# A change to a kernel

A Trainium2 kernel in Tile for eight cores. Each change is traced through the code before it is run; then its result is given, and at the end why.

## The inputs

From the reference program:

~~~python
D_MODEL = 1024
BATCH = 1
SEQ = 1024
DEPTH = 1
GRID_W = 64
CTX_LEN = 256
D_MIX = D_MODEL
D_ATTN = D_MIX // 2
D_CONV = D_MIX - D_ATTN
HEAD_DIM = 64
N_HEADS = D_ATTN // HEAD_DIM
WIN_H = 8
WIN_W = 16
CONV_K = 3
ROPE_THETA = 10000.0
RMS_EPS = 1e-6
SPLIT_POINTS = (D_ATTN, 2 * D_ATTN, 3 * D_ATTN, 4 * D_ATTN,
                4 * D_ATTN + D_CONV, 4 * D_ATTN + 2 * D_CONV, 4 * D_ATTN + 3 * D_CONV)
D_IN = 4 * D_ATTN + 4 * D_CONV
kernel_name = "hybrid_natten_shortconv_dit_block"
_drawn_inputs = setup_float32
def setup_float32(seed: int = 0) -> dict:
    key = jax.random.key(0)
    ks = jax.random.split(key, 14)
    f32 = jnp.float32
    x = jax.random.normal(ks[0], (BATCH, SEQ, D_MODEL), f32)
    c = jax.random.normal(ks[1], (BATCH, D_MODEL), f32)
    ctx = jax.random.normal(ks[2], (BATCH, CTX_LEN, D_MODEL), f32)
    c_ctx = jax.random.normal(ks[3], (D_MODEL,), f32)
    w_ada = jax.random.normal(ks[4], (DEPTH, D_MODEL, 3 * D_MODEL), f32) * (0.5 * D_MODEL ** -0.5)
    b_ada = jax.random.normal(ks[5], (DEPTH, 3 * D_MODEL), f32) * 0.01
    norm_g = 1.0 + 0.1 * jax.random.normal(ks[6], (DEPTH, D_MODEL), f32)
    w_in = jax.random.normal(ks[7], (DEPTH, D_MODEL, D_IN), f32) * D_MODEL ** -0.5
    q_norm_g = 1.0 + 0.1 * jax.random.normal(ks[8], (DEPTH, HEAD_DIM), f32)
    k_norm_g = 1.0 + 0.1 * jax.random.normal(ks[9], (DEPTH, HEAD_DIM), f32)
    rpb = 0.1 * jax.random.normal(ks[10], (DEPTH, N_HEADS, 2 * WIN_H - 1, 2 * WIN_W - 1), f32)
    conv_w = jax.random.normal(ks[11], (DEPTH, CONV_K, D_CONV), f32) * CONV_K ** -0.5
    conv_b = 0.01 * jax.random.normal(ks[12], (DEPTH, D_CONV), f32)
    w_out = jax.random.normal(ks[13], (DEPTH, D_MIX, D_MODEL), f32) * D_MIX ** -0.5
    return {"x": x, "c": c, "ctx": ctx, "c_ctx": c_ctx, "w_ada": w_ada, "b_ada": b_ada,
            "norm_g": norm_g, "w_in": w_in, "q_norm_g": q_norm_g, "k_norm_g": k_norm_g,
            "rpb": rpb, "conv_w": conv_w, "conv_b": conv_b, "w_out": w_out}
def setup_float32(seed=0):
    import zlib
    import numpy as np
    out = dict(_drawn_inputs(seed))
    spreads = {}
    factors = {'ctx': 6.223,
     'b_ada': 7.052,
     'q_norm_g': 8.0,
     'k_norm_g': 8.0,
     'rpb': 50.423,
     'conv_b': 36.693}
    for name, (base, spread) in spreads.items():
        noise = np.random.default_rng([zlib.crc32(name.encode()), seed]).standard_normal(out[name].shape)
        drawn = base * np.exp(spread * noise) if base else spread * noise
        out[name] = __import__('jax').numpy.asarray(drawn.astype(out[name].dtype))
    for name, factor in factors.items():
        out[name] = (out[name] * factor).astype(out[name].dtype)
    return out
def setup_inputs():
    return {k: jnp.asarray(v).astype(jnp.bfloat16) for k, v in setup_float32(0).items()}
~~~

## The kernel

This version passes the check below.

~~~python
import contextlib
import ml_dtypes
import numpy as np
import concourse.bass as bass
from concourse import mybir
from concourse.libnrt import PhysicalAddress, get_dma_mask_from_physical, logical_to_physical_core_id
AF = mybir.ActivationFunctionType
ALU = mybir.AluOpType
AX = mybir.AxisListType
BF = mybir.dt.bfloat16
F32 = mybir.dt.float32
ALL8 = ("core_a", "core_b", "hbm")
NEG = -1e30
PADR = 8
KC0 = (0, 8, 24, 40)
KW = (24, 31, 31, 24)
def input_shard_spec():
    return {
        "c": (None, ALL8),
        "ctx": (None, ALL8, None),
        "c_ctx": (ALL8,),
        "w_ada": (None, ALL8, None),
        "rpb": (None, ALL8, None, None),
        "conv_w": (None, None, ALL8),
        "conv_b": (None, ALL8),
        "w_out": (None, None, ALL8),
    }
def _constants():
    ident = np.eye(128)
    perm = np.zeros((128, 128))
    for m in range(128):
        if (m // 16) % 2 == 0:
            perm[m + 16, m] = -1.0
        else:
            perm[m - 16, m] = 1.0
    ones = np.zeros((128, 128))
    ones[:64, :64] = 1.0 / 64
    ones[64:, 64:] = 1.0 / 64
    cb = np.concatenate([ident, perm, ones, ident[::-1]], 1)
    inv = 10000.0 ** (-np.arange(16) / 16.0)
    tab = np.ones((128, 2, 80))
    for p in range(128):
        d = p % 64
        f = d % 16
        if d < 32:
            ang = np.arange(16) * inv[f]
            tab[p, 0, 0:16], tab[p, 1, 0:16] = np.cos(ang), np.sin(ang)
        else:
            ang = np.arange(64) * inv[f]
            tab[p, 0, 16:80], tab[p, 1, 16:80] = np.cos(ang), np.sin(ang)
    rows, cols = np.arange(16), np.arange(64)
    rs = np.clip(rows - 4, 0, 8)
    cs = np.clip(cols - 8, 0, 48)
    qh = np.zeros((48, 16, 64))
    kh = np.zeros((48, 16, 64))
    for i in rows:
        qh[i, i, :] = 1.0
        bad = (rows < rs[i]) | (rows >= rs[i] + 8)
        kh[i, bad, :] = NEG
    for j in cols:
        b, ci = j // 16, j % 16
        r = 16 + 16 * (b % 2) + ci
        qh[r, :, j] = 1.0
        win = np.arange(KC0[b], KC0[b] + KW[b])
        bad = win[(win < cs[j]) | (win >= cs[j] + 16)]
        kh[r][:, bad] = NEG
    qh = qh.reshape(48, 2, 8, 4, 16).transpose(0, 1, 3, 2, 4)
    hot = np.concatenate([qh.reshape(48, 1024), kh.reshape(48, 1024)], 1)
    b16 = ml_dtypes.bfloat16
    return cb.astype(b16), tab.reshape(128, 160).astype(np.float32), hot.astype(b16)
def kernel(tc, ins, outs):
    nc = tc.nc
    V, S, T, G = nc.vector, nc.scalar, nc.tensor, nc.gpsimd
    out = outs[0][0]
    x = ins["x"][0]
    cb_np, tab_np, hot_np = _constants()
    cb_d = nc.inline_tensor(cb_np, name="c_mats")
    tab_d = nc.inline_tensor(tab_np, name="c_rope")
    hot_d = nc.inline_tensor(hot_np, name="c_hot")
    pad_d = nc.dram_tensor("rpb_pad", [31 * 31], BF)
    with (
        tc.sbuf_pool(name="sb", bufs=1) as sb,
        tc.sbuf_pool(name="wk", bufs=2) as wk,
        tc.manual_schedule(),
    ):
        cT = sb.tile([128, 2], BF, name="cT")
        wa = sb.tile([128, 2048], BF, name="wa")
        wg = sb.tile([128, 1024], BF, name="wg")
        xs = sb.tile([128, 1024], BF, name="xs")
        cx = sb.tile([32, 1024], BF, name="cx")
        w = sb.tile([128, 8, 8, 64], BF, name="w")
        vr = sb.tile([32, 128], BF, name="vr")
        vq = sb.tile([6, 128], BF, name="vq")
        cb = sb.tile([128, 512], BF, name="cb")
        tab = sb.tile([128, 2, 80], F32, name="tab")
        qt = sb.tile([112, 8, 128], BF, name="qt")
        kt_ = sb.tile([112, 16, 64], BF, name="kt_")
        prow = sb.tile([1, 961], BF, name="prow")
        toep = sb.tile([128, 2, 2, 372], BF, name="toep")
        wo = sb.tile([128, 8, 128], BF, name="wo")
        xres = sb.tile([128, 2, 4, 128], BF, name="xres")
        ident, perm, onesm, flip = (cb[:, i * 128 : i * 128 + 128] for i in range(4))
        mall = sb.tile([128, 8, 32], F32, name="mall")
        gall = sb.tile([128, 8], F32, name="gall")
        xall = [sb.tile([128, 8, 8, 32], BF, name=f"xall{c}") for c in range(5)]
        mixall = [sb.tile([128, 8, 4, 128], BF, name=f"mixall{t}") for t in range(2)]
        fin = [sb.tile([128, 8, 128], BF, name=f"fin{t}") for t in range(8)]
        shared = [mall, gall, *xall, *mixall, *fin]
        DEP = mybir.DependencyInfo(mybir.DependencyClass.Sync, mybir.DependencyReason.DATA)
        def after(inst, target):
            tc.add_manual_dep(inst.ins, target.ins.name, DEP, reason="load order")
        with tc.collective(
            replica_groups=[list(range(8))],
            shared_outs=[t[:] for t in shared],
            sems=7 + 18,
        ) as cc:
            nsem = iter(cc.sems)
            def gather(dst, src, **kw):
                s = next(nsem)
                pat = kw or {"repeat": "R p f -> S p R f"}
                inc = cc.remote_dma_broadcast_einops(dst, src, remote_sem=s, **pat)
                cc.wait_inc(s, inc, acquire=[dst])
            eps = sb.tile([128, 1], F32, name="eps")
            warm = sb.tile([128, 1], F32, name="warm")
            V.memset(eps[:], 1e-6)
            V.memset(vq[:], 0.0)
            onef = sb.tile([128, 128], F32, name="onef")
            V.memset(onef[:], 1.0)
            V.memset(prow[:], 0.0)
            S.dma_start(out=cT[:, 0:1], in_=ins["c"].rearrange("o k -> k o"))
            S.dma_start(out=cT[:, 1:2], in_=ins["c_ctx"].rearrange("(k o) -> k o", o=1))
            S.dma_start(out=wa[:, 0:1024], in_=ins["w_ada"][0][:, 0:1024])
            S.activation(warm[:], eps[:], AF.Exp)
            pid = nc.sync.partition_id()
            xsv = x.rearrange("(c r j) d -> r c j d", c=4, r=8)
            nc.sync.dma_start(out=xs[:], in_=xsv[bass.ds(pid, 1)].rearrange("o c j d -> (o c) j d"))
            nc.sync.dma_start(out=cb[:], in_=cb_d[:, :])
            nc.sync.dma_start(out=wa[:, 1024:2048], in_=ins["w_ada"][0][:, 1024:2048])
            G.dma_start(out=vr[0:24, :], in_=ins["b_ada"][0].rearrange("(t p) -> t p", p=128))
            G.dma_start(out=vr[24:32, :], in_=ins["norm_g"][0].rearrange("(t p) -> t p", p=128))
            G.dma_start(out=cx[:], in_=ins["ctx"][0])
            G.dma_start(out=vq[0:1, 0:64], in_=ins["q_norm_g"][:, :])
            G.dma_start(out=vq[0:1, 64:128], in_=ins["k_norm_g"][:, :])
            G.dma_start(out=vq[1:2, 0:64], in_=ins["k_norm_g"][:, :])
            G.dma_start(out=vq[2:5, 64:128], in_=ins["conv_w"][0])
            G.dma_start(out=vq[5:6, 0:64], in_=ins["conv_b"][:, :])
            wv = ins["w_in"][0].rearrange("(t p) (s r j) -> p t s r j", p=128, s=8, r=8)
            slot_of = (0, 1, 2, 3, 5, 4, 7, 6)
            def load_w(s):
                return nc.sync.dma_start(out=w[:, :, slot_of[s], :], in_=wv[:, :, s, bass.ds(pid, 1), :])
            nc.sync.dma_start(out=prow[0:1, PADR * 31 : (PADR + 15) * 31], in_=ins["rpb"][0].rearrange("o a b -> o (a b)"))
            for i in range(4):
                load_w(i)
            nc.sync.dma_start(out=pad_d.rearrange("(o f) -> o f", o=1), in_=prow[:])
            p1 = contextlib.ExitStack()
            ps = p1.enter_context(tc.psum_pool(name="ps1", bufs=1))
            A = ps.tile([128, 1024], F32, name="A", tag="s0")
            B = ps.tile([128, 1024], F32, name="B", tag="s1")
            mps = ps.tile([128, 512], F32, name="mps", tag="o")
            e = sb.tile([128, 2], F32, name="e")
            S.activation(e[:], cT[:], AF.Exp, scale=-1.0)
            S.activation(warm[:], eps[:], AF.Abs_reciprocal_sqrt)
            V.tensor_scalar_add(e[:], e[:], 1.0)
            V.reciprocal(e[:], e[:])
            sc = sb.tile([128, 2], BF, name="sc")
            V.tensor_mul(sc[:], e[:], cT[:])
            vps = ps.tile([128, 64], BF, name="vps", tag="c0")
            for t in range(16):
                T.matmul(mps[:, 2 * t : 2 * t + 2], wa[:, t * 128 : t * 128 + 128], sc[:], start=True, stop=True)
            ssq = sb.tile([128, 4], F32, name="ssq")
            junk = sb.tile([128, 512], BF, name="junk")
            junk2 = sb.tile([128, 1024], BF, name="junk2")
            S.activation(junk2[:, 0:512], xs[:, 0:512], AF.Square, accum_out=ssq[:, 0:1])
            V.scalar_tensor_tensor(
                junk[:], xs[:, 512:1024], 1.0, xs[:, 512:1024], op0=ALU.mult, op1=ALU.mult, accum_out=ssq[:, 1:2]
            )
            V.tensor_scalar(ssq[:, 2:3], ssq[:, 1:2], 1.0 / 1024, 1e-6, op0=ALU.mult, op1=ALU.add)
            rst = sb.tile([128, 2], F32, name="rst")
            S.activation(rst[:, 0:1], ssq[:, 0:1], AF.Abs_reciprocal_sqrt, bias=ssq[:, 2:3], scale=1.0 / 1024)
            S.activation(junk2[0:32, :], cx[:], AF.Square, accum_out=ssq[0:32, 3:4])
            S.activation(rst[0:32, 1:2], ssq[0:32, 3:4], AF.Abs_reciprocal_sqrt, bias=eps[0:32, :], scale=1.0 / 1024)
            V.tensor_scalar_mul(xs[:], xs[:], rst[:, 0:1])
            xps = ps.tile([128, 8, 128], BF, name="xps", tag="pt")
            for k in range(8):
                T.transpose(xps[:, k, :], xs[:, k * 128 : k * 128 + 128], ident)
            def warmup(n):
                for _ in range(n):
                    T.matmul(B[:, 0:512], ident, wa[:, 0:512], start=True, stop=True)
            T.transpose(vps[:, 0:32], vr[:], ident[0:32, 0:32])
            warmup(3)
            msb = sb.tile([128, 16, 2], F32, name="msb")
            V.tensor_copy(msb[:].rearrange("p t o -> p (t o)"), mps[:, 0:32])
            gather(mall[:], msb[:].rearrange("p t o -> p (t o)"))
            xc = [sb.tile([128, 8, 32], BF, name=f"xc{c}") for c in range(5)]
            def send_x(c):
                gather(xall[c][:].rearrange("p r k j -> p r (k j)"), xc[c][:].rearrange("p k j -> p (k j)"))
            for c in range(4):
                ev = V.tensor_copy(xc[c][:], xps[:, :, 32 * c : 32 * c + 32])
                send_x(c)
                if c == 0:
                    after(nc.sync.dma_start(out=tab[:].rearrange("p a b -> p (a b)"), in_=tab_d[:, :]), ev)
            vT = sb.tile([128, 64], F32, name="vT")
            V.tensor_copy(vT[:, 0:32], vps[:, 0:32])
            b8 = sb.tile([128, 24], F32, name="b8")
            V.tensor_scalar_mul(b8[:, 16:24], vT[:, 16:24], 0.125)
            msum = sb.tile([128, 16, 2], F32, name="msum")
            V.reduce_sum(msum[:].rearrange("p t o -> p (t o)"), mall[:].rearrange("p r f -> p f r"), axis=AX.X)
            V.tensor_tensor(msum[:], msum[:], vT[:, 0:16].unsqueeze(2).to_broadcast([128, 16, 2]), op=ALU.add)
            aT = sb.tile([128, 8, 2], F32, name="aT")
            shT = sb.tile([128, 8, 2], BF, name="shT")
            V.scalar_tensor_tensor(
                aT[:], msum[:, 8:16, :], 1.0, vT[:, 24:32].unsqueeze(2).to_broadcast([128, 8, 2]),
                op0=ALU.add, op1=ALU.mult,
            )
            V.tensor_copy(shT[:], msum[:, 0:8, :])
            ws = sb.tile([128, 8, 512], BF, name="ws")
            wc = sb.tile([128, 8, 128], BF, name="wc")
            wf = w[:].rearrange("p k s j -> p k (s j)")
            def scale_w(k, lo, hi, eng):
                eng.tensor_scalar_mul(ws[:, k, lo:hi], wf[:, k, lo:hi], aT[:, k, 0:1])
            def scale_wc(k, eng):
                eng.tensor_scalar_mul(wc[:, k, :], wf[:, k, 64:192], aT[:, k, 1:2])
            bia = sb.tile([128, 5], F32, name="bia")
            hb = sb.tile([128, 5], F32, name="hb")
            def bias_mm(dst, m):
                cols = wf[:, :, 64:192] if m == 4 else wf[:, :, m * 128 : m * 128 + 128]
                for k in range(8):
                    T.matmul(dst, cols[:, k, :], shT[:, k, m // 4 : m // 4 + 1], start=(k == 0), stop=(k == 7))
            for k in range(8):
                scale_w(k, 0, 128, V)
            warmup(2)
            bias_mm(mps[:, 64:65], 0)
            bias_mm(mps[:, 65:66], 1)
            bias_mm(mps[:, 66:67], 4)
            for k in range(8):
                S.activation(ws[:, k, 128:256], wf[:, k, 128:256], AF.Copy, scale=aT[:, k, 0:1])
            V.tensor_copy(bia[:, 0:2], mps[:, 64:66])
            V.tensor_copy(bia[:, 4:5], mps[:, 66:67])
            def proj(acc, m, c, ks=range(8)):
                last = None
                for k in ks:
                    last = T.matmul(
                        acc.rearrange("p (r j) -> p r j", r=8),
                        ws[:, k, m * 128 : m * 128 + 128],
                        xall[c][:, :, k, :],
                        start=(k == 0), stop=(k == 7),
                    )
                return last
            qn = sb.tile([128, 1024], BF, name="qn")
            H = [slice(0, 512), slice(512, 1024)]
            sq = [sb.tile([128, 512], BF, name=f"sq{i}") for i in range(3)]
            raw = [sb.tile([128, 512], BF, name=f"raw{i}") for i in range(3)]
            rs = [sb.tile([128, 512], BF, name=f"rs{i}") for i in range(3)]
            ra = [sb.tile([128, 512], BF, name=f"ra{i}") for i in range(2)]
            rb_ = [sb.tile([128, 512], BF, name=f"rb{i}") for i in range(2)]
            nat = "p (i c j) -> p i c j"
            def norm1(i, acc, n, b, npart):
                S.activation(raw[i][:, 0:n], acc, AF.Identity, bias=bia[:, b : b + 1])
                V.tensor_mul(sq[i][0:npart, 0:n], raw[i][0:npart, 0:n], raw[i][0:npart, 0:n])
            def norm2(i, ms, n, npart):
                T.matmul(ms[0:npart], onesm[0:npart, 0:npart], sq[i][0:npart, 0:n], start=True, stop=True)
                S.activation(rs[i][0:npart, 0:n], ms[0:npart], AF.Abs_reciprocal_sqrt, bias=eps[0:npart, :])
            def rope1(h):
                V.tensor_mul(
                    qn[:, H[h]].rearrange("p (c i j) -> p i c j", c=4, i=8),
                    raw[h][:].rearrange(nat, i=8, c=4), rs[h][:].rearrange(nat, i=8, c=4),
                )
                V.tensor_mul(ra[h][:], qn[:, H[h]], rope[0][:, H[h]])
                V.tensor_mul(rb_[h][:], qn[:, H[h]], rope[1][:, H[h]])
            def rope2(h, rp):
                T.matmul(rp[:], ident, ra[h][:], start=True, stop=False)
                T.matmul(rp[:], perm, rb_[h][:], start=False, stop=True)
            def rope3(h, rp):
                def put_k(op):
                    op(
                        kt_[0:64, h * 8 : h * 8 + 8, :].rearrange("p i (c j) -> p c i j", c=4),
                        rp[64:128, :].rearrange("p (c i j) -> p c i j", c=4, i=8),
                    )
                def put_q(op):
                    op(qt[0:64, 4 * h : 4 * h + 4, :].rearrange("p a b -> p (a b)"), rp[0:64, :])
                if h == 0:
                    put_q(S.copy)
                    put_k(S.copy)
                else:
                    put_k(V.tensor_copy)
                    put_q(V.tensor_copy)
            def pa(c):
                return proj(A[:, 256 * c : 256 * c + 256], 0, c)
            def pb(c):
                return proj(B[:, 256 * c : 256 * c + 256], 1, c)
            warmup(1)
            a0 = pa(0)
            pb(0)
            V.tensor_scalar_mul(cx[:], cx[:], rst[0:32, 1:2])
            cps = ps.tile([128, 8, 32], BF, name="cps", tag="c1")
            for k in range(8):
                T.transpose(cps[:, k, :], cx[:, k * 128 : k * 128 + 128], ident[0:32, 0:32])
            T.transpose(vps[:, 32:38], vq[:], ident[0:6, 0:6])
            V.tensor_copy(vT[:, 32:38], vps[:, 32:38])
            gg = sb.tile([128, 3], F32, name="gg")
            V.tensor_copy(gg[:, 0:1], vT[:, 32:33])
            V.tensor_scalar_mul(gg[0:64, 0:1], vT[0:64, 32:33], 0.125)
            V.scalar_tensor_tensor(gg[0:64, 1:2], vT[0:64, 32:33], 0.125, vT[0:64, 33:34], op0=ALU.mult, op1=ALU.mult)
            rope = []
            for a in range(2):
                r = sb.tile([128, 16, 64], BF, name=f"rope{a}")
                tg = sb.tile([128, 16], F32, name=f"tg{a}")
                V.tensor_scalar_mul(tg[:], tab[:, a, 0:16], gg[:, 0:1])
                rope.append((r[:].rearrange("p a b -> p (a b)"), tg))
            ev4 = V.tensor_copy(xc[4][:], cps[:])
            for h in range(2):
                for a in range(2):
                    r, tg = rope[a]
                    G.tensor_tensor(
                        r[:, h * 512 : h * 512 + 512].rearrange("p (c i j) -> p i c j", c=4, i=8),
                        tg[:, 8 * h : 8 * h + 8].unsqueeze(2).unsqueeze(3).to_broadcast([128, 8, 4, 16]),
                        tab[:, a, 16:80].rearrange("p (c j) -> p c j", c=4).unsqueeze(1).to_broadcast([128, 8, 4, 16]),
                        op=ALU.mult,
                    )
                if h == 0:
                    send_x(4)
            rope = [r for r, _ in rope]
            after(load_w(4), a0)
            load_w(5)
            after(load_w(6), ev4)
            load_w(7)
            nc.sync.dma_start(out=qt[64:112, :, :].rearrange("p a b -> p (a b)"), in_=hot_d[:, 0:1024])
            nc.sync.dma_start(out=kt_[64:112, :, :].rearrange("p a b -> p (a b)"), in_=hot_d[:, 1024:2048])
            for rb in range(2):
                for bi in range(2):
                    off = (PADR + (7, 3)[rb]) * 31 + (15, 7)[bi] - 7 * 31 - 15
                    src = bass.AP(tensor=pad_d, offset=off, ap=[[31, 8], [1, 16], [1, 372]])
                    nc.sync.dma_start(out=toep[:, rb, bi, :], in_=src)
            nc.sync.dma_start(out=wg[:], in_=ins["w_ada"][0][:, 2048:3072])
            wov = ins["w_out"][0].rearrange("(h r p) n -> h p r n", h=2, p=64)
            nc.sync.dma_start(out=wo[64:128, :, :], in_=wov[0])
            nc.sync.dma_start(out=wo[0:64, :, :], in_=wov[1])
            xrv = x.rearrange("(b i c j) (r n) -> b i j c r n", b=2, i=8, c=4, r=8)
            for rb in range(2):
                for b in range(4):
                    nc.sync.dma_start(out=xres[:, rb, b, :], in_=xrv[rb, :, :, b, bass.ds(pid, 1), :].rearrange("i j o n -> i j (o n)"))
            c1 = [sb.tile([128, 512], BF, name=f"c1{h}") for h in range(2)]
            d1 = [sb.tile([128, 512], BF, name=f"d1{h}") for h in range(2)]
            th = sb.tile([128, 1024], BF, name="th")
            tz = sb.tile([64, 1024], BF, name="tz")
            sz = sb.tile([128, 16, 64], BF, name="sz")
            szf = sz[:].rearrange("p a b -> p (a b)")
            wz = sb.tile([64, 1024], BF, name="wz")
            mix = sb.tile([128, 2, 4, 128], BF, name="mix")
            yb = [sb.tile([64, 512], BF, name=f"yb{h}") for h in range(2)]
            td = sb.tile([128, 1026], BF, name="td")
            hcb = sb.tile([128, 1], F32, name="hcb")
            dw = sb.tile([128, 3, 64], BF, name="dw")
            accs, ys = {}, {}
            def conv_prep():
                V.tensor_scalar_mul(hcb[0:64, :], vT[0:64, 37:38], 0.5)
                for i in range(3):
                    V.tensor_scalar(dw[64:128, i, :], ident[64:128, 64:128], vT[64:128, 34 + i : 35 + i], 0.5, op0=ALU.mult, op1=ALU.mult)
                V.memset(td[:, 0:1], 0.0)
                V.memset(td[:, 1025:1026], 0.0)
            def cd(m, h, q):
                if q == 0:
                    accs[m, h] = ps.tile([128, 512], F32, name=f"acc{m}{h}", tag=f"c{3 - m}")
                c = q // 2
                proj(accs[m, h][:, 256 * c : 256 * c + 256], m, 2 * h + c, range(4 * (q % 2), 4 * (q % 2) + 4))
            conv_prep()
            for k in range(8):
                scale_w(k, 384, 512, G)
            pa(1)
            norm1(0, A[:, H[0]], 512, 0, 128)
            pb(1)
            pa(2)
            ms0 = ps.tile([128, 512], F32, name="ms0", tag="pt")
            norm2(0, ms0, 512, 128)
            for k in range(8):
                scale_wc(k, V)
            vz = sb.tile([128, 16, 64], BF, name="vz")
            vzf = vz[:].rearrange("p a b -> p (a b)")
            S.activation(vzf[:, H[0]], B[:, H[0]], AF.Identity, bias=bia[:, 1:2])
            rope1(0)
            pa(3)
            norm1(1, A[:, H[1]], 512, 0, 128)
            pb(2)
            rp0 = ps.tile([128, 512], F32, name="rp0", tag="c0")
            rope2(0, rp0)
            rope3(0, rp0)
            ms1 = ps.tile([128, 512], F32, name="ms1", tag="pt")
            norm2(1, ms1, 512, 128)
            for k in range(8):
                scale_w(k, 256, 384, V)
            cacc = ps.tile([128, 512], F32, name="cacc", tag="c1")
            for k in range(8):
                T.matmul(
                    cacc[:, 0:256].rearrange("p (r j) -> p r j", r=8), wc[:, k, :], xall[4][:, :, k, :],
                    start=(k == 0), stop=(k == 7),
                )
            pb(3)
            V.tensor_mul(
                qn[:, H[1]].rearrange("p (c i j) -> p i c j", c=4, i=8),
                raw[1][:].rearrange(nat, i=8, c=4), rs[1][:].rearrange(nat, i=8, c=4),
            )
            norm1(2, cacc[:, 0:256], 256, 4, 64)
            V.tensor_mul(ra[1][:], qn[:, H[1]], rope[0][:, H[1]])
            V.tensor_mul(rb_[1][:], qn[:, H[1]], rope[1][:, H[1]])
            bcd = ps.tile([128, 512], F32, name="bcd", tag="o")
            bias_mm(bcd[:, 0:1], 2)
            bias_mm(bcd[:, 1:2], 3)
            S.activation(vzf[:, H[1]], B[:, H[1]], AF.Identity, bias=bia[:, 1:2])
            vcT = raw[2]
            msc = ps.tile([128, 512], F32, name="msc", tag="pt")
            norm2(2, msc[:, 0:256], 256, 64)
            S.activation(warm[:], eps[:], AF.Exp)
            cd(2, 0, 0)
            rp1 = ps.tile([128, 512], F32, name="rp1", tag="c0")
            rope2(1, rp1)
            for q in range(1, 4):
                cd(2, 0, q)
            kc = sb.tile([64, 256], BF, name="kc")
            V.scalar_tensor_tensor(kc[:], raw[2][0:64, 0:256], gg[0:64, 1:2], rs[2][0:64, 0:256], op0=ALU.mult, op1=ALU.mult)
            rope3(1, rp1)
            V.tensor_copy(bia[:, 2:4], bcd[:, 0:2])
            V.tensor_scalar_mul(hb[:, 2:4], bia[:, 2:4], 0.5)
            vwin = []
            for b in range(4):
                n = 4 * KW[b]
                t_ = sb.tile([64, 16 * 31], BF, name=f"vwin{b}")
                G.tensor_copy(
                    t_[:, 0 : 4 * n].rearrange("p (a b) -> p a b", a=16),
                    vz[0:64, :, KC0[b] : KC0[b] + KW[b]],
                )
                vwin.append(t_)
            vw = []
            vc = sb.tile([128, 128], BF, name="vc")
            def vwin_pe():
                vtp = ps.tile([128, 4, 256], BF, name="vtp", tag="pt")
                vcp = ps.tile([128, 128], BF, name="vcp", tag="o")
                for b in range(4):
                    n = 4 * KW[b]
                    for g in range(4):
                        T.transpose(vtp[0:n, b, g * 64 : g * 64 + 64], vwin[b][:, g * n : g * n + n], ident[0:64, 0:64])
                for g in range(2):
                    T.transpose(vcp[:, g * 64 : g * 64 + 64], vcT[64:128, g * 128 : g * 128 + 128], ident[64:128, 64:128])
                vw.extend((vtp, vcp))
            def vwin_ev():
                vtp, vcp = vw
                vw.clear()
                t_ = sb.tile([128, 4, 256], BF, name="vw")
                V.tensor_copy(t_[0:124, 1:3, :], vtp[0:124, 1:3, :])
                V.tensor_copy(t_[0:96, 0:4:3, :], vtp[0:96, 0:4:3, :])
                vw.extend(t_[:, b, :] for b in range(4))
                V.tensor_copy(vc[:], vcp[:])
            def ev_c(h):
                S.activation(c1[h][:], accs[2, h][:], AF.Identity, bias=bia[:, 2:3])
            def ev_d(h):
                S.activation(d1[h][:], accs[3, h][:], AF.Identity, bias=bia[:, 3:4])
            def ev_z(h):
                S.activation(tz[:, H[h]], accs[3, h][0:64, :], AF.Tanh, bias=hb[0:64, 3:4], scale=0.5)
            def conv_td(h):
                V.tensor_mul(td[:, 1 + h * 512 : 513 + h * 512], c1[h][:], d1[h][:])
            def conv_wz(h):
                V.scalar_tensor_tensor(wz[:, H[h]], tz[:, H[h]], 1.0, td[0:64, 1 + h * 512 : 513 + h * 512], op0=ALU.add, op1=ALU.mult)
            def conv1(h):
                y = ps.tile([128, 512], F32, name=f"y{h}", tag="c0")
                for i in range(3):
                    T.matmul(y[0:64, :], dw[64:128, i, :], td[64:128, i + h * 512 : i + h * 512 + 512], start=(i == 0), stop=(i == 2))
                ys[h] = y
            def ev_y(h):
                S.activation(yb[h][:], ys[h][0:64, :], AF.Identity, bias=hcb[0:64, :])
            def conv2(h):
                V.tensor_mul(
                    mix[0:64, h].rearrange("p c (i j) -> p i c j", i=8),
                    yb[h][:].rearrange("p (i c j) -> p i c j", i=8, c=4),
                    wz[:, H[h]].rearrange("p (i c j) -> p i c j", i=8, c=4),
                )
                gather(mixall[h][0:64].rearrange("p r c n -> p r (c n)"), mix[0:64, h].rearrange("p c n -> p (c n)"))
            def tanh_za(h):
                S.activation(th[64:128, H[h]], vzf[64:128, H[h]], AF.Tanh, scale=0.5)
            def silu_za(h):
                V.scalar_tensor_tensor(szf[64:128, H[h]], th[64:128, H[h]], 1.0, vzf[64:128, H[h]], op0=ALU.add, op1=ALU.mult)
            gsb = sb.tile([128, 8], F32, name="gsb")
            gcol = sb.tile([128, 1], F32, name="gcol")
            gid = sb.tile([128, 128], F32, name="gid")
            gbc = sb.tile([128, 128], BF, name="gbc")
            def gate_edge():
                gp = ps.tile([128, 512], F32, name="gp", tag="c1")
                for t in range(8):
                    T.matmul(gp[:, t : t + 1], wg[:, t * 128 : t * 128 + 128], sc[:, 0:1], start=True, stop=True)
                for m in (2, 3):
                    for k in range(8):
                        T.matmul(
                            gp[:, 6 + m : 7 + m], ws[:, k, m * 128 : m * 128 + 128], xall[2][:, 0, k, 0:1],
                            start=(k == 0), stop=(k == 7),
                        )
                V.tensor_add(gsb[:], gp[:, 0:8], b8[:, 16:24])
                gather(gall[:], gsb[:], rearrange="R p S -> S p R")
                edge = sb.tile([128, 2], F32, name="edge")
                V.tensor_add(edge[:], gp[:, 8:10], bia[:, 2:4])
                V.tensor_mul(td[:, 513:514], edge[:, 0:1], edge[:, 1:2])
            def gate2():
                V.reduce_sum(gcol[:], gall[:], axis=AX.X)
                V.tensor_scalar_mul(gid[:], ident, gcol[:])
            def gate3():
                gps = ps.tile([128, 512], F32, name="gps", tag="o")
                T.matmul(gps[:, 0:128], onef[:], gid[:], start=True, stop=True)
                V.tensor_copy(gbc[:], gps[:, 0:128])
                G.tensor_tensor(wo[:], wo[:], gbc[:].unsqueeze(1).to_broadcast([128, 8, 128]), op=ALU.mult)
            pes, pTs, ls, nms, sps = {}, {}, {}, {}, {}
            late, ops, ons, obs = {}, {}, {}, {}
            def geo(t):
                rb, b = t // 4, t % 4
                return rb, b, KW[b], 12 * KW[b]
            def score(t):
                rb, b, W, L = geo(t)
                sp = ps.tile([128, 1024], F32, name=f"sp{t}", tag=f"s{t % 2}")
                sps[t] = sp
                lat = sp[:, 512 - L : 512].rearrange("p (a b) -> p a b", a=12)
                T.matmul(lat, qt[:, t, :], kt_[:, 4 * rb : 4 * rb + 12, KC0[b] : KC0[b] + W], start=True, stop=False)
                tp = toep[:, rb, 0 if b == 0 else 1, :].rearrange("p (a b) -> p a b", a=12)[:, :, 0:W]
                T.matmul(lat, flip, tp, start=False, stop=True)
                T.matmul(sp[:, 512:768], qn[0:64, t * 128 : t * 128 + 128], kc[:], start=True, stop=True)
            def rowmax(t):
                _, _, _, L = geo(t)
                nms[t] = wk.tile([128, 1], F32, name="nm")
                V.reduce_max(nms[t][:], sps[t][:, 512 - L : 768], axis=AX.X, negate=True)
            def expo(t):
                _, _, _, L = geo(t)
                pes[t] = wk.tile([128, 640], BF, name="pe")
                ls[t] = sb.tile([128, 1], F32, name=f"l{t}")
                S.activation(pes[t][:, 0 : L + 256], sps[t][:, 512 - L : 768], AF.Exp, bias=nms[t][:], accum_out=ls[t][:])
            def flipP(t):
                _, _, W, L = geo(t)
                pt = late["pt"]
                for j in range(3):
                    T.transpose(pt[:, j, :], pes[t][:, 4 * W * j : 4 * W * j + 128], ident)
                for j in range(2):
                    T.transpose(pt[:, 3 + j, :], pes[t][:, L + 128 * j : L + 128 * j + 128], ident)
            def evacP(t):
                pTs[t] = wk.tile([128, 5, 128], BF, name="pT")
                S.copy(pTs[t][:], late["pt"][:])
            def value(t):
                rb, b, W, L = geo(t)
                late["o"] = ps.tile([128, 512], F32, name=f"ot{t}", tag="o")
                ot = late["o"][:, 0:64]
                for j in range(3):
                    g = rb + j
                    T.matmul(ot, pTs[t][0 : 4 * W, j, :], vw[b][0 : 4 * W, g * 64 : g * 64 + 64], start=(j == 0), stop=False)
                for j in range(2):
                    T.matmul(ot, pTs[t][:, 3 + j, :], vc[:, j * 64 : j * 64 + 64], start=False, stop=(j == 1))
            def normalise(t):
                V.reciprocal(ls[t][:], ls[t][:])
                ons[t] = wk.tile([128, 64], BF, name="on")
                V.tensor_scalar_mul(ons[t][:], late["o"][:, 0:64], ls[t][:])
            def flipO(t):
                late["oT"] = ps.tile([128, 1024], BF, name=f"oT{t}", tag="o" if t < 5 else "s0")
                T.transpose(late["oT"][64:128, 0:128], ons[t][:], ident)
            def mixing(t):
                rb, b, _, _ = geo(t)
                V.scalar_tensor_tensor(
                    mix[64:128, rb, b, :].rearrange("p (i j) -> p i j", i=8),
                    late["oT"][64:128, 0:128].rearrange("p (i j) -> p i j", i=8),
                    0.5, sz[64:128, 8 * rb : 8 * rb + 8, 16 * b : 16 * b + 16], op0=ALU.mult, op1=ALU.mult,
                )
                gather(mixall[rb][64:128, :, b, :], mix[64:128, rb, b, :])
            def outproj(t):
                rb, b, _, _ = geo(t)
                ops[t] = ps.tile([128, 512], F32, name=f"op{t}", tag=("c1", "c1", "c1", "c0", "c1", "s1", "c0", "c1")[t])
                for r in range(8):
                    T.matmul(ops[t][:, 0:128], mixall[rb][:, r, b, :], wo[:, r, :], start=(r == 0), stop=(r == 7))
            def final(t):
                rb, b, _, _ = geo(t)
                obs[t] = sb.tile([128, 128], BF, name=f"ob{t}")
                V.tensor_add(obs[t][:], ops[t][:, 0:128], xres[:, rb, b, :])
                if t < 3:
                    gather(fin[t][:], obs[t][:])
                    store(t, nc.sync)
            def store(t, queue):
                queue.dma_start(
                    out=out.rearrange("(b i c j) d -> b c i j d", b=2, i=8, c=4)[t // 4, t % 4],
                    in_=fin[t][:].rearrange("p r n -> p (r n)"),
                )
            def deliver(ts):
                sems = [next(nsem) for _ in ts]
                engines = [mybir.EngineType.Pool, mybir.EngineType.SP, mybir.EngineType.Activation]
                for arm in tc.SwitchCoreId(engines, n=512):
                    rank = arm.logical % 8
                    root = logical_to_physical_core_id(arm.logical - rank, arm.node_id_4)
                    pa = PhysicalAddress.from_phys(root, node_id=arm.node_id_4)
                    mask = get_dma_mask_from_physical(int(arm) % 128, root)
                    for t, sem in zip(ts, sems):
                        cc.remote_dma(
                            fin[t][:, rank, :], obs[t][:], remote_sem=sem,
                            pid=pa.pnc, routing_id=pa.rid, dma_engine_mask=mask,
                        )
                    if rank == 0:
                        for n, t in enumerate(ts):
                            cc.wait_inc(sems[n], 96, acquire=[fin[t][:]])
                            store(t, (nc.sync, nc.scalar)[n % 2])
            score(0)
            score(1)
            rowmax(0)
            ev_c(0)
            tanh_za(0)
            expo(0)
            tanh_za(1)
            rowmax(1)
            for q in range(2):
                cd(3, 0, q)
            vwin_pe()
            vwin_ev()
            silu_za(0)
            late["pt"] = ps.tile([128, 5, 128], BF, name="pt", tag="pt")
            pe = {
                0: [(cd, 3, 0, 2), (cd, 3, 0, 3), (gate_edge,)],
                1: [(cd, 2, 1, 0), (cd, 2, 1, 1)],
                2: [(conv1, 0), (cd, 2, 1, 2), (cd, 2, 1, 3)],
                3: [(cd, 3, 1, 0), (cd, 3, 1, 1)],
                4: [(cd, 3, 1, 2), (cd, 3, 1, 3), (outproj, 0)],
                5: [(conv1, 1), (outproj, 1)],
                6: [(outproj, 2)],
                7: [(outproj, 3)],
                8: [(outproj, 4)],
            }
            act = {
                1: [(ev_d, 0), (ev_z, 0)],
                2: [(ev_y, 0)],
                3: [(ev_c, 1)],
                4: [(ev_d, 1), (ev_z, 1)],
                5: [(ev_y, 1)],
            }
            dve = {
                1: [(conv_td, 0), (silu_za, 1)],
                2: [(conv_wz, 0), (gate2,)],
                3: [(conv2, 0)],
                5: [(conv_wz, 1)],
            }
            post = {4: [(conv_td, 1)], 5: [(conv2, 1)]}
            fins = {5: [(final, 0)], 6: [(final, 1)], 7: [(final, 2)], 8: [(final, 3)]}
            def run(jobs, i):
                for f, *a in jobs.get(i, ()):
                    f(*a)
            for i in range(9):
                if i + 2 < 8:
                    score(i + 2)
                if i == 3:
                    gate3()
                if i >= 1:
                    value(i - 1)
                    normalise(i - 1)
                if i + 1 < 8:
                    expo(i + 1)
                if i < 8:
                    flipP(i)
                    evacP(i)
                run(fins, i)
                if i + 2 < 8:
                    rowmax(i + 2)
                if True:
                    run(pe, i)
                    run(act, i)
                    run(dve, i)
                else:
                    run(act, i)
                    run(dve, i)
                    run(pe, i)
                if i >= 1:
                    flipO(i - 1)
                    mixing(i - 1)
                run(post, i)
            final(4)
            for t in range(5, 8):
                outproj(t)
                final(t)
            deliver((3, 4, 5, 6, 7))
            p1.close()
~~~

## The check

Each version is built for the chip and then run in the instruction-level simulator with its race detector on. The run must end, and the outputs must be finite and agree with the reference within bounds. A version can fail by a data race, a semaphore race, a deadlock, NaN or inf, wrong values, a read of memory that it has not written, or a refusal by the build. The simulator fills memory that was never written with NaN and refuses most reads of bytes that still belong to an earlier tile. Tile gives a tile its slot at its first write; tiles of one tag take their slots in the order in which the code first writes them, while other ready work may be reordered; a deadlock over slots is found when the kernel is built.

## Change 1, to the kernel above

~~~diff
--- before.py
+++ after.py
@@ -328,8 +328,8 @@
             nc.sync.dma_start(out=kt_[64:112, :, :].rearrange("p a b -> p (a b)"), in_=hot_d[:, 1024:2048])
             for rb in range(2):
                 for bi in range(2):
-                    off = (PADR + (7, 3)[rb]) * 31 + (15, 7)[bi] - 7 * 31 - 15
-                    src = bass.AP(tensor=pad_d, offset=off, ap=[[31, 8], [1, 16], [1, 372]])
+                    off = (PADR + (7, 3)[rb]) * 31 + (15, 7)[bi]
+                    src = bass.AP(tensor=pad_d, offset=off, ap=[[-31, 8], [-1, 16], [1, 372]])
                     nc.sync.dma_start(out=toep[:, rb, bi, :], in_=src)
             nc.sync.dma_start(out=wg[:], in_=ins["w_ada"][0][:, 2048:3072])
             wov = ins["w_out"][0].rearrange("(h r p) n -> h p r n", h=2, p=64)
@@ -514,14 +514,17 @@
                 sp = ps.tile([128, 1024], F32, name=f"sp{t}", tag=f"s{t % 2}")
                 sps[t] = sp
                 lat = sp[:, 512 - L : 512].rearrange("p (a b) -> p a b", a=12)
-                T.matmul(lat, qt[:, t, :], kt_[:, 4 * rb : 4 * rb + 12, KC0[b] : KC0[b] + W], start=True, stop=False)
-                tp = toep[:, rb, 0 if b == 0 else 1, :].rearrange("p (a b) -> p a b", a=12)[:, :, 0:W]
-                T.matmul(lat, flip, tp, start=False, stop=True)
+                T.matmul(lat, qt[:, t, :], kt_[:, 4 * rb : 4 * rb + 12, KC0[b] : KC0[b] + W], start=True, stop=True)
                 T.matmul(sp[:, 512:768], qn[0:64, t * 128 : t * 128 + 128], kc[:], start=True, stop=True)
             def rowmax(t):
-                _, _, _, L = geo(t)
+                rb, b, W, L = geo(t)
+                mx = wk.tile([128, 2], F32, name="mx")
                 nms[t] = wk.tile([128, 1], F32, name="nm")
-                V.reduce_max(nms[t][:], sps[t][:, 512 - L : 768], axis=AX.X, negate=True)
+                V.reduce_max(mx[:, 0:1], sps[t][:, 512:768], axis=AX.X)
+                lat = sps[t][:, 512 - L : 512].rearrange("p (a b) -> p a b", a=12)
+                tp = toep[:, rb, 0 if b == 0 else 1, :].rearrange("p (a b) -> p a b", a=12)[:, :, 0:W]
+                V.tensor_tensor_reduce(lat, lat, tp, 1.0, mx[:, 0:1], ALU.add, ALU.max, mx[:, 1:2])
+                V.tensor_scalar_mul(nms[t][:], mx[:, 1:2], -1.0)
             def expo(t):
                 _, _, _, L = geo(t)
                 pes[t] = wk.tile([128, 640], BF, name="pe")
~~~

### Trace

1. The hunks.
 - Hunk 1: the DRAM access pattern for the four `toep` loads. The offset loses `- 7 * 31 - 15` and the steps become `[[-31, 8], [-1, 16], [1, 372]]`. It touches `pad_d` (961 bf16), `toep` and the sync queue.
 - Hunk 2, `score`: the `flip` matmul is removed and the first matmul becomes `stop=True`. It touches the tags s0/s1, first bank.
 - Hunk 2, `rowmax`: a new `mx` tile in `wk` (two slots), a `reduce_max` over the context part, an in-place `tensor_tensor_reduce` on PSUM, and a negating multiply into `nms[t]`.

2. Hunk 1, values. Does each partition receive the row that the score needs? Formerly partition p = (i', j') held `pad[base - 232 + 31 i' + j' + f]`, since 7*31 + 15 = 232. `flip` is `ident[::-1]`, so output m took toep row 127 - m, where i' = 7 - i and j' = 15 - j. The sum gives `pad[base - 31 i - j + f]`. The new pattern starts at base and steps by -31 and -1, so partition (i, j) holds `pad[base - 31 i - j + f]`. Partition 0 holds base + f, a middle one (3, 5) base - 98 + f, and the last (7, 15) base - 232 + f. The query order in `qt` is i then j within a block (`"p (c i j)"` for each half), so p = 16 i + j on both sides. The orientation is correct without the flip.

3. Hunk 1, bounds. The four bases are:
 - rb 0: 15*31 + 15 = 480, and 15*31 + 7 = 472.
 - rb 1: 11*31 + 15 = 356, and 11*31 + 7 = 348.

 The lowest element read is 348 - 232 = 116 and the highest is 480 + 371 = 851. Both lie in 0..960, and `prow` writes all 961 elements to `pad_d`: a memset zeroes it, then rows 8..22 are loaded. The bytes covered are those of the old pattern, row for row.

4. Hunk 1, legality. Are negative steps allowed in a DMA source? The SBUF destination takes its partition from dim 0, and `toep[:, rb, bi, :]` does so. The source is DRAM, whose innermost run is still `[1, 372]`, so a descriptor still moves one contiguous 744-byte run per row; only the order of row starts is reversed. The Trainium skill does not say whether DMA takes a negative outer step. The printed code holds no check against it either. This stays an open builder risk: a bounds computation or an overlap tracker that assumes ascending steps would misjudge the range. The ordering with the store of `prow` into `pad_d` also relies on the tracked overlap. The store covers the whole tensor, so a correctly computed footprint meets it.

5. Hunk 2, `score`. With t = 0, W = 24 and L = 288, the matmul writes columns 224..511 in bank 0 of the tile. The context matmul writes 512..767, in bank 1. Each is now a single-instruction group. A dropped second matmul could leave the bias missing, but the bias arrives in `rowmax`, so the question moves there. For b = 1, L = 372 and the columns are 140..511; for t = 7, L = 288 again. The accumulation flags are consistent, since nothing later adds to these columns by matmul.

6. `rowmax`, operands. `lat` is fp32 in PSUM, shape [128, 12, W], contiguous. `tp` is bf16 in SBUF, row step 31, shape [128, 12, W]. The PSUM page of the Trainium skill limits a VectorE instruction to one tensor input from PSUM; here only `lat` is in PSUM. It also requires 4-byte writes to PSUM, and the output is fp32. Both patterns have two free dims. The pointer scalar `mx[:, 0:1]` and the accumulator `mx[:, 1:2]` are fp32 [128, 1] in SBUF, starting at partition 0 like everything else, so no quadrant split arises.

7. `rowmax`, meaning. The positional arguments read as out, in0, in1, scale 1.0, initial scalar, op0 add, op1 max, accumulator. Under that reading lat becomes (lat + tp) * 1.0 and the accumulator becomes max(context max, max of the sum). The old code took the maximum over 512 - L..767 of the biased scores, which is the same number. `nms` receives its negative, matching `negate=True`. Masked entries sit near -1e30 or -2e30, finite in fp32. The signature itself is not printed; the argument kinds fit this order.

8. In-place overlap. Could writing `lat` damage unread inputs? Input and output have the same address for each element, and a PSUM operand rules out the two-port mode with its split halves. Each element is read before its own result is written. No damage follows.

9. Same-engine ordering. `reduce_max` writes `mx[:, 0:1]`, which the next instruction reads as a scalar; the accumulator is then read by `tensor_scalar_mul`. The Vector page warns that the DRAIN does not make such a read safe; a semaphore is needed. These are ordinary tile accesses, and Tile generates the semaphores from tile accesses. Nothing is written raw here. The code order is write, read, write, read.

10. Order against `expo` and PE. `expo(t)` reads `sps[t][:, 512 - L : 768]` and must see the biased values. The code order is rowmax(0), expo(0), rowmax(1), then expo(1) in iteration 0. In iteration i, `rowmax(i + 2)` comes after `score(i + 2)` and before the next iteration's `expo(i + 2)`; the last is rowmax(7) in iteration 5 and expo(7) in iteration 6. The VectorE write lies inside the tile, so ScalarE waits for it by data dependence as well as for `nms[t]`. `score(i + 2)` takes the slot of `sp{i}` only after rowmax(i) and expo(i), both traced earlier. PE meanwhile writes the other s tag or other tags, which are other banks, so no collision arises.

11. Deadlock. The wait for `toep` moves from PE to VectorE. On the sync queue the loads ahead of toep wait for `a0` and `ev4`, and ev4 is a VectorE copy traced well before rowmax(0). `mx` alternates two slots, and the previous user of a slot is on the same engine, two calls back. No cycle appears. `flip` is left unread, and no wait depended on it beyond tile dependencies. The SBUF growth is two tiny slots.

12. Weighing. No wrong index, stale read or unordered pair was found. The riskiest new access is the in-place PSUM update that `expo` then reads, closed by `V.tensor_tensor_reduce(lat, lat, tp, ...)` standing between `score` and `expo` on the same tile. What remains open is the builder's acceptance of the negative DRAM steps and of the fused reduce with a pointer initial value; a refusal would come first if either is unsupported. The forecast is a pass, with refusal as the main alternative.

Verdict before the run: it passes the check (chance of passing: 66 in 100).

### Result

The version was refused by the build.

~~~text
ValueError: I-369: neuron-cc cannot compile the DMA traced at kernel.py:382. Its source access pattern on rpb_pad is [[-31, 8], [-1, 16], [1, 372]] ([step, count] in elements, after Bass reshaped it to match the other side), starting at element 480. Dim 0 has a step of -31, and only a later dim may step backwards through DRAM. Issue one DMA for each step of dim 0, or copy in forward order and reorder afterwards (a matmul with a flipped identity reverses the partitions of finite values).
~~~

## Trying a fix

The message refuses the first `toep` load: element 480 is (8 + 7) * 31 + 15, the offset for `rb` 0 and `bi` 0. Its dim 0 steps by -31 in `src = bass.AP(...)`, the line hunk 1 changed; step 4 left that step open. One line builds all four loads, so 472, 356 and 348 have the same fault. Each partition must still hold `pad[base - 31 i - j + f]`, because `rowmax` adds `tp` without a flip. Splitting by dim 0 would leave `[-1, 16]` as the leading step. The repair therefore loads forward, from base - 232, and reverses each 372-column block once with `flip` before `score(0)`, then copies it back into `toep`. `score` and `rowmax` stay as changed.

~~~diff
--- before.py
+++ after.py
@@ -329,6 +329,6 @@
             for rb in range(2):
                 for bi in range(2):
-                    off = (PADR + (7, 3)[rb]) * 31 + (15, 7)[bi]
-                    src = bass.AP(tensor=pad_d, offset=off, ap=[[-31, 8], [-1, 16], [1, 372]])
+                    off = (PADR + (7, 3)[rb]) * 31 + (15, 7)[bi] - 7 * 31 - 15
+                    src = bass.AP(tensor=pad_d, offset=off, ap=[[31, 8], [1, 16], [1, 372]])
                     nc.sync.dma_start(out=toep[:, rb, bi, :], in_=src)
             nc.sync.dma_start(out=wg[:], in_=ins["w_ada"][0][:, 2048:3072])
@@ -599,4 +599,9 @@
                             cc.wait_inc(sems[n], 96, acquire=[fin[t][:]])
                             store(t, (nc.sync, nc.scalar)[n % 2])
+            for rb in range(2):
+                for bi in range(2):
+                    fl = ps.tile([128, 512], F32, name=f"fl{rb}{bi}", tag=("pt", "o")[bi])
+                    T.matmul(fl[:, 0:372], flip, toep[:, rb, bi, :], start=True, stop=True)
+                    V.tensor_copy(toep[:, rb, bi, :], fl[:, 0:372])
             score(0)
             score(1)
~~~

All four sources now step forward, and output partition p takes row 127 - p, exact in bf16 because each sum has one nonzero term. A block needs 1488 bytes, within one bank. Tags `pt` and `o` last held `msc` and `bcd`, both read in earlier code, and `vtp` and `vcp` follow, so no slot cycle appears. The main risk is the first build of `V.tensor_tensor_reduce`, whose signature or pointer initial value the first refusal may have hidden. Chance of passing: 70 in 100.

The patched version passed the check.

The run confirms that the forward loads build and that `toep`, reversed on chip, gives right values with `V.tensor_tensor_reduce` as the change wrote it; the patched version was not run on a chip. The patch cures the fault. It gives up hunk 1 and keeps four `flip` matmuls, and `score(0)` now stands behind all four loads on TensorE. One forward DMA per partition row of each block would be another way to keep the reversal in the loads (not run).

## Why change 1 failed

By the message, only a later dim of a DMA's DRAM source may step backwards, so -31 in dim 0 offends and the -1 in dim 1 is not named. The other three loads would likely be refused too (not run). Before the change the pattern stepped forward in every dim, and the `flip` matmul in `score` supplied the reversal on TensorE.

On a chip. The build refuses this version, so no program exists and nothing reaches a chip.

The trace in hindsight. Step 4 stood at the right place and asked the right question, "are negative steps allowed in a DMA source?", but left it as an "open builder risk", which step 12 weighed below a pass. It reasoned from the innermost run `[1, 372]` and from descriptors, which says nothing about whether the compiler accepts the outer step. It also did not tell dim 0 from later dims, as the message does.

The printed code offered a hint: the passing kernel reads `[[31, 8], [1, 16], [1, 372]]` forwards and undoes the reversal with `flip` in the matmul that adds the bias to each score. A pattern that makes that flip needless deserved the doubt, though the hint alone does not prove the rule.

The arithmetic of steps 2 and 3 holds on recount. Step 7's argument order for `V.tensor_tensor_reduce` was inferred; the patched version passes with that call unchanged, which supports it in the simulator. Step 12 named refusal as the main alternative, for two candidates; only the DMA step was reported.

To carry over. When a change reverses a DMA's DRAM source, check the sign of dim 0's step first: by the message, only a later dim may step backwards. Correct indices and bounds do not settle whether the pattern compiles.
